# A change to a kernel

A Trainium2 kernel in Tile. Each change is traced through the code before it is run; then its result is given, and at the end why.

## The inputs

From the reference program:

~~~python
D_MODEL = 2048
BATCH = 1
SEQ = 256
DEPTH = 2
C_A = 512
H_B = 16
HEAD_DIM = 64
C_B = H_B * HEAD_DIM
C_C = 512
POOL_WINDOWS = (2, 4, 8, 16)
N_POOL_GROUPS = len(POOL_WINDOWS)
C_G = C_C // N_POOL_GROUPS
MIX_WIDTH = C_A + C_B + C_C
IN_WIDTH = 2 * C_A + 3 * C_B + C_C
CONV_WIDTH = 31
CONV_HALF = CONV_WIDTH // 2
DILATED_PATTERNS = ((128, 1), (512, 4), (2048, 16))
ATTN_BLOCK = 64
ROT_DIM = HEAD_DIM // 4
ROPE_THETA = 500000.0
FFN_HIDDEN = int(math.ceil((8 * D_MODEL / 3) / 256) * 256)
EPS = 1e-6
NEG = -1e30
kernel_name = "hybrid_conv_dilatedattn_pool_encoder"
_drawn_inputs = setup_inputs
def setup_inputs(seed: int = 0) -> dict:
    key = jax.random.key(seed)
    ks = jax.random.split(key, 20)
    f32 = jnp.float32
    def nrm(k, shape, scale):
        return jax.random.normal(k, shape, f32) * scale
    def gain(k, shape):
        return 1.0 + 0.05 * jax.random.normal(k, shape, f32)
    return {
        "x": jax.random.normal(ks[0], (BATCH, SEQ, D_MODEL), f32),
        "w_in": nrm(ks[1], (DEPTH, D_MODEL, IN_WIDTH), D_MODEL ** -0.5),
        "conv_w": nrm(ks[2], (DEPTH, CONV_WIDTH, C_A), CONV_WIDTH ** -0.5),
        "conv_b": nrm(ks[3], (DEPTH, C_A), 0.02),
        "conv_ln_g": gain(ks[4], (DEPTH, C_A)),
        "conv_ln_b": nrm(ks[5], (DEPTH, C_A), 0.02),
        "pool_w": nrm(ks[6], (DEPTH, N_POOL_GROUPS, C_G, C_G), C_G ** -0.5),
        "pool_scale": gain(ks[7], (DEPTH, C_C)),
        "g_mix": gain(ks[8], (DEPTH, MIX_WIDTH)),
        "w_out": nrm(ks[9], (DEPTH, MIX_WIDTH, D_MODEL), MIX_WIDTH ** -0.5),
        "g_pre_mix": gain(ks[10], (DEPTH, D_MODEL)),
        "g_post_mix": gain(ks[11], (DEPTH, D_MODEL)),
        "g_pre_ffn": gain(ks[12], (DEPTH, D_MODEL)),
        "g_post_ffn": gain(ks[13], (DEPTH, D_MODEL)),
        "w_gate": nrm(ks[14], (DEPTH, D_MODEL, FFN_HIDDEN), D_MODEL ** -0.5),
        "w_up": nrm(ks[15], (DEPTH, D_MODEL, FFN_HIDDEN), D_MODEL ** -0.5),
        "w_down": nrm(ks[16], (DEPTH, FFN_HIDDEN, D_MODEL), FFN_HIDDEN ** -0.5),
    }
def setup_inputs(seed=0):
    import zlib
    import numpy as np
    out = dict(_drawn_inputs(seed))
    spreads = {}
    factors = {'conv_ln_b': 4.083}
    for name, (base, spread) in spreads.items():
        noise = np.random.default_rng([zlib.crc32(name.encode()), seed]).standard_normal(out[name].shape)
        drawn = base * np.exp(spread * noise) if base else spread * noise
        out[name] = __import__('jax').numpy.asarray(drawn.astype(out[name].dtype))
    for name, factor in factors.items():
        out[name] = (out[name] * factor).astype(out[name].dtype)
    return out
~~~

## The kernel

This version passes the check below.

~~~python
from contextlib import ExitStack
import concourse.bass as bass
import concourse.tile as tile
from concourse import mybir
from concourse._compat import with_exitstack
F32 = mybir.dt.float32
F32R = mybir.dt.float32r
AF = mybir.ActivationFunctionType
ALU = mybir.AluOpType
AX = mybir.AxisListType
P = 128
S = 256
NT = S // P
D = 2048
KD = D // P
DEPTH = 2
C_A = 512
C_B = 1024
HALF_B = C_B // 2
HD = 64
ROT = 16
NHH = HALF_B // HD
FFN = 5632
CW = 31
CPAD = CW // 2
EPS = 1e-6
NB = 512
WIN_POOL = (2, 4, 8, 16)
LAG = 4
AHEAD = 3
RING = 8
RAW = 4
WARM = 3
@with_exitstack
def hybrid_encoder_kernel(
    ctx: ExitStack,
    tc: tile.TileContext,
    x, w_in, conv_w, conv_b, conv_ln_g, conv_ln_b, pool_w, pool_scale, g_mix,
    w_out, g_pre_mix, g_post_mix, g_pre_ffn, g_post_ffn, w_gate, w_up, w_down,
    c_ident, c_mask, c_rope, c_pool, out,
):
    nc = tc.nc
    ctx.enter_context(tc.manual_schedule())
    cst = ctx.enter_context(tc.tile_pool(name="cst", bufs=1))
    xp = ctx.enter_context(tc.tile_pool(name="xp", bufs=1))
    s4 = ctx.enter_context(tc.tile_pool(name="s4", bufs=23))
    s2 = ctx.enter_context(tc.tile_pool(name="s2", bufs=6))
    sm = ctx.enter_context(tc.tile_pool(name="sm", bufs=3))
    rawp = ctx.enter_context(tc.tile_pool(name="rawp", bufs=RAW))
    hlp = ctx.enter_context(tc.tile_pool(name="hlp", bufs=RING))
    acc0 = ctx.enter_context(tc.tile_pool(name="acc0", bufs=2, space=bass.MemoryType.PSUM))
    acc1 = ctx.enter_context(tc.tile_pool(name="acc1", bufs=2, space=bass.MemoryType.PSUM))
    trp = ctx.enter_context(tc.tile_pool(name="trp", bufs=2, space=bass.MemoryType.PSUM))
    scp = ctx.enter_context(tc.tile_pool(name="scp", bufs=1, space=bass.MemoryType.PSUM))
    pop = ctx.enter_context(tc.tile_pool(name="pop", bufs=1, space=bass.MemoryType.PSUM))
    accp = (acc0, acc1)
    class Job:
        def __init__(self, w, c0, kts, stat, done):
            self.w, self.c0, self.kts, self.stat, self.done = w, c0, kts, stat, done
            self.ps = [None, None]
    groups = []
    segments = []
    def add_jobs(jobs):
        for job in jobs:
            n = len(job.kts)
            for i in range(0, n, 2):
                groups.append((job, i))
    raw_t = {}
    hl_t = {}
    seg_start = {"g": 0, "mix": False}
    ptr = {"dma": 0, "prep": 0}
    def emit_dma(g):
        job, i = groups[g]
        k0 = job.kts[i][0]
        assert job.kts[i + 1][0] == k0 + 1
        t = rawp.tile([P, 2, NB], F32, tag="raw", name="raw")
        nc.sync.dma_start(
            t,
            job.w[k0 * P : (k0 + 2) * P, job.c0 : job.c0 + NB].rearrange(
                "(k p) n -> p k n", p=P
            ),
        )
        raw_t[g] = t
    def emit_prep(g):
        raw = raw_t.pop(g)
        hl = hlp.tile([P, 2, 2, NB], F32R, tag="hl", name="hl")
        if g == 0:
            nc.vector.tensor_copy(hl[:, 0], raw)
        else:
            nc.scalar.activation(hl[:, 0], raw, AF.Copy)
        eng = nc.gpsimd if pool_share(g) else nc.vector
        eng.tensor_tensor(hl[:, 1], raw, hl[:, 0].bitcast(F32), ALU.subtract)
        hl_t[g] = hl
    def pool_share(g):
        o = g - seg_start["g"]
        return seg_start["mix"] and (28 <= o < 60 and o % 4 == 0 or 54 <= o < 60)
    def pump(limit, tail):
        while ptr["prep"] < min(limit, len(groups)) and ptr["prep"] < tail + RING:
            while ptr["dma"] < min(ptr["prep"] + RAW, len(groups)):
                emit_dma(ptr["dma"])
                ptr["dma"] += 1
            emit_prep(ptr["prep"])
            ptr["prep"] += 1
    def emit_mm(g, t):
        job, i = groups[g]
        n = len(job.kts)
        if i == 0:
            job.ps[t] = accp[t].tile([P, NB], F32, tag=f"acc{t}", name=f"acc{t}")
        ps = job.ps[t]
        hl = hl_t[g]
        for j in range(2):
            xh, xl = job.stat(t, job.kts[i + j][1])
            first = i + j == 0
            last = i + j == n - 1
            nc.tensor.matmul(ps, xh, hl[:, 0, j], start=first, stop=False)
            nc.tensor.matmul(ps, xh, hl[:, 1, j], start=False, stop=False)
            nc.tensor.matmul(ps, xl, hl[:, 0, j], start=False, stop=last)
        if t == 1:
            hl_t.pop(g)
        if i + 2 >= n:
            job.ps[t] = None
            job.done(t, ps)
    tasks = []
    clock = {"step": 0}
    def spawn(gen, delay=0):
        tasks.append([clock["step"] + delay, gen])
    def run_tasks():
        i = 0
        while i < len(tasks):
            due, gen = tasks[i]
            if due <= clock["step"]:
                try:
                    w = next(gen)
                    tasks[i][0] = clock["step"] + (w or 1)
                except StopIteration:
                    tasks.pop(i)
                    continue
            i += 1
        clock["step"] += 1
    def rsqrt_mean(ss, n, cols, name):
        tot = ss
        if cols > 1:
            tot = sm.tile([P, 1], F32, tag="tot", name="tot")
            nc.vector.tensor_reduce(tot, ss, AX.X, ALU.add)
        ms = sm.tile([P, 1], F32, tag="ms", name="ms")
        nc.gpsimd.tensor_scalar(ms, tot, 1.0 / n, EPS, ALU.mult, ALU.add)
        rs = sm.tile([P, 1], F32, tag=name, name=name)
        nc.gpsimd.tensor_tensor(rs, ms, half_neg, ALU.pow)
        return rs
    def sumsq(dst, src):
        junk = sm.tile([P, NB], mybir.dt.bfloat16, tag="scratch", name="junk", bufs=1)
        nc.scalar.activation(junk, src, AF.Square, accum_out=dst)
    def transpose4(srcs, dst, gcol):
        pst = trp.tile([P, 4, P], F32, tag="tr", name="tr")
        for j in range(4):
            nc.tensor.transpose(pst[:, j], srcs[j], ident)
        if gcol is None:
            nc.scalar.activation(dst[:, 0], pst, AF.Copy)
            nc.vector.tensor_tensor(dst[:, 1], pst, dst[:, 0].bitcast(F32), ALU.subtract)
        else:
            for j in range(4):
                g = gT[:, gcol + j : gcol + j + 1]
                nc.scalar.activation(dst[:, 0, j], pst[:, j], AF.Copy, scale=g)
            for j in range(4):
                g = gT[:, gcol + j : gcol + j + 1]
                nc.vector.scalar_tensor_tensor(
                    dst[:, 1, j], pst[:, j], g, dst[:, 0, j].bitcast(F32),
                    ALU.mult, ALU.subtract,
                )
    def blocks4(ap):
        return [ap[:, j * P : (j + 1) * P] for j in range(4)]
    def hl_tile(name):
        return s4.tile([P, 2, 4, P], F32R, tag="s4", name=name)
    def buf4(name, shape=(P, NT, NB)):
        return s4.tile(list(shape), F32, tag="s4", name=name)
    xT = {}
    yT = {}
    yB = {}
    fT = {}
    rs_in = {}
    def stat_of(store):
        def stat(t, k):
            tl = store[t, k // 4]
            return tl[:, 0, k % 4], tl[:, 1, k % 4]
        return stat
    def xT_first(t, b):
        d = hl_tile("xT")
        transpose4(blocks4(xt[t, b]), d, 4 * b)
        xT[t, b] = d
    outs = {}
    oss = {}
    gpost = {}
    gpre = {}
    xg = {}
    def load_gain(src, l, dst):
        for h in range(2):
            g = s4.tile([P, 2, NB], F32, tag="s4", name="gain")
            nc.sync.dma_start(
                g, src[l, h * 1024 : (h + 1) * 1024].rearrange("(a n) -> a n", a=2)
                .partition_broadcast(P)
            )
            dst[h] = g
    def out_chunk_final(t, n):
        o = outs[n][:, t]
        if n == 0:
            oss[t] = sm.tile([P, 4], F32, tag=f"oss{t}", name="oss")
        sumsq(oss[t][:, n : n + 1], o)
        if n < 3:
            gain_chunk(t, n)
    def gain_chunk(t, n, eng=nc.gpsimd):
        o = outs[n][:, t]
        eng.tensor_tensor(o, o, gpost[n // 2][:, n % 2], ALU.mult)
    rs_post = {}
    def residual_scale(t):
        rs_post[t] = rsqrt_mean(oss[t], D, 4, f"rsp{t}")
    def x_update(t, n):
        nc.vector.scalar_tensor_tensor(
            xt[t, n], outs[n][:, t], rs_post[t], xt[t, n], ALU.mult, ALU.add
        )
    def x_gain(t, n, eng):
        g = s2.tile([P, NB], F32, tag="s2", name="xg")
        eng.tensor_tensor(g, xt[t, n], gpre[n // 2][:, n % 2], ALU.mult)
        xg[t, n] = g
    def x_store(t, n):
        nc.sync.dma_start(
            out[0, t * P : (t + 1) * P, n * NB : (n + 1) * NB], xt[t, n]
        )
    def xT_next(t, n):
        d = hl_tile("xT")
        transpose4(blocks4(xg.pop((t, n))), d, None)
        xT[t, n] = d
    ssx = {}
    def pre_sumsq(t, ns):
        if 0 in ns:
            ssx[t] = sm.tile([P, 4], F32, tag="ssx", name="ssx")
        for n in ns:
            sumsq(ssx[t][:, n : n + 1], xt[t, n])
    def pre_scale(t):
        ss = ssx[t]
        rs_in[t] = rsqrt_mean(ss, D, 4, f"rsin{t}")
    def mixer_jobs(l):
        st = {}
        bc = {}
        def load_layer():
            st["base"] = clock["step"] - 8
            lnp = s4.tile([P, 2, NB], F32, tag="s4", name="lnp")
            nc.sync.dma_start(lnp[:, 0], conv_ln_g[l].partition_broadcast(P))
            nc.sync.dma_start(lnp[:, 1], conv_ln_b[l].partition_broadcast(P))
            pq = s4.tile([P, 2, NB], F32, tag="s4", name="pq")
            psc = pq[:, 0]
            nc.sync.dma_start(psc, pool_scale[l].partition_broadcast(P))
            pw = pq[:, 1].rearrange("p (g d) -> p g d", g=4)
            nc.sync.dma_start(pw, pool_w[l].rearrange("g c d -> c g d"))
            pm = []
            for t in range(NT):
                m = s4.tile([P, 4, S], F32, tag="s4", name="pm")
                nc.sync.dma_start(m, c_pool[:, t * P : (t + 1) * P].rearrange("g p s -> p g s"))
                pm.append(m)
            bc.update(lnp=lnp, psc=psc, pw=pw, pm=pm)
        def gate_done(t, ps):
            if t == 0:
                st["sig"] = buf4("sig")
            nc.scalar.activation(st["sig"][:, t], ps, AF.Sigmoid, scale=rs_in[t])
        def a_done(t, ps):
            if t == 0:
                st["h"] = buf4("h")
                st["hT"] = buf4("hT", (P, 4, S))
            nc.vector.scalar_tensor_tensor(
                st["h"][:, t], ps, rs_in[t], st["sig"][:, t], ALU.mult, ALU.mult
            )
            spawn(a_transpose(t), 2)
        def a_transpose(t):
            pst = trp.tile([P, 4, P], F32, tag="tr", name="tr")
            for j in range(4):
                nc.tensor.transpose(pst[:, j], st["h"][:, t, j * P : (j + 1) * P], ident)
            nc.scalar.activation(
                st["hT"][:, :, t * P : (t + 1) * P], pst, AF.Copy
            )
            if t == NT - 1:
                spawn(conv_task(), 1)
            return
            yield
        def conv_task():
            acc = buf4("cacc", (P, 4, S))
            n = 0
            for k in [CPAD] + [k for k in range(CW) if k != CPAD]:
                lo, hi = max(0, CPAD - k), min(S, S + CPAD - k)
                for c in range(4):
                    w = cwT[:, c, l * CW + k : l * CW + k + 1]
                    src = st["hT"][:, c, lo + k - CPAD : hi + k - CPAD]
                    if k == CPAD:
                        b = gT[:, G_CB + l * 4 + c : G_CB + l * 4 + c + 1]
                        nc.vector.tensor_scalar(acc[:, c], src, w, b, ALU.mult, ALU.add)
                    else:
                        nc.vector.scalar_tensor_tensor(
                            acc[:, c, lo:hi], src, w, acc[:, c, lo:hi], ALU.mult, ALU.add
                        )
                    n += 1
                    if n % 7 in (0, 3):
                        yield
            yA = buf4("yA")
            st["yA"] = yA
            for t in range(NT):
                yield 2
                pst = trp.tile([P, 4, P], F32, tag="tr", name="tr")
                for c in range(4):
                    nc.tensor.transpose(pst[:, c], acc[:, c, t * P : (t + 1) * P], ident)
                yield
                bs = sm.tile([P, 6], F32, tag="bs", name="bs")
                nc.vector.bn_stats(bs, pst.rearrange("p a b -> p (a b)"))
                mv = sm.tile([P, 2], F32, tag="mv", name="mv")
                nc.vector.bn_aggr(mv, bs)
                ve = sm.tile([P, 1], F32, tag="ve", name="ve")
                nc.gpsimd.tensor_scalar(ve, mv[:, 1:2], EPS, None, ALU.add)
                rstd = sm.tile([P, 1], F32, tag="rstd", name="rstd")
                nc.gpsimd.tensor_tensor(rstd, ve, half_neg, ALU.pow)
                yield
                y = yA[:, t]
                nc.vector.tensor_scalar(
                    y, pst.rearrange("p a b -> p (a b)"), mv[:, 0:1], rstd,
                    ALU.subtract, ALU.mult,
                )
                nc.gpsimd.tensor_tensor(y, y, bc["lnp"][:, 0], ALU.mult)
                nc.gpsimd.tensor_tensor(y, y, bc["lnp"][:, 1], ALU.add)
            yield 1
            for t in range(NT):
                nc.scalar.activation(yA[:, t], yA[:, t], AF.Silu)
            for t in range(NT):
                y = yA[:, t]
                ss = sm.tile([P, 1], F32, tag="ssA", name="ssA")
                sumsq(ss, y)
                rs = rsqrt_mean(ss, C_A, 1, "rsA")
                yield
                nc.scalar.activation(y, y, AF.Copy, scale=rs)
                yield
                d = hl_tile("yTA")
                transpose4(blocks4(y), d, G_MX + l * KD)
                yT[t, 0] = d
        def pool_done(t, ps):
            if t == 0:
                st["u"] = buf4("u")
            nc.scalar.activation(st["u"][:, t], ps, AF.Copy, scale=rs_in[t])
            if t == NT - 1:
                spawn(pool_task(), 2)
        def pool_task():
            pT = buf4("pT", (P, 4, S))
            for hf in range(2):
                pst = trp.tile([P, 2, S], F32, tag="tr", name="tr")
                for gi in range(2):
                    g = 2 * hf + gi
                    for t in range(NT):
                        nc.tensor.matmul(
                            pst[:, gi], st["u"][:, t, g * P : (g + 1) * P],
                            bc["pm"][t][:, g], start=t == 0, stop=t == NT - 1,
                        )
                nc.scalar.activation(pT[:, 2 * hf : 2 * hf + 2], pst, AF.Copy)
                yield
            yC = buf4("yC")
            yield
            for t in range(NT):
                pst = trp.tile([P, 4, P], F32, tag="tr", name="tr")
                for g in range(4):
                    nc.tensor.matmul(
                        pst[:, g], pT[:, g, t * P : (t + 1) * P], bc["pw"][:, g],
                        start=True, stop=True,
                    )
                y = yC[:, t]
                nc.vector.tensor_tensor(
                    y, pst.rearrange("p a b -> p (a b)"), bc["psc"], ALU.mult
                )
                ss = sm.tile([P, 1], F32, tag="ssC", name="ssC")
                sumsq(ss, y)
                rs = rsqrt_mean(ss, C_A, 1, "rsC")
                yield 2
                nc.scalar.activation(y, y, AF.Copy, scale=rs)
                yield
            while clock["step"] < st["base"] + 68:
                yield
            for t in range(NT):
                d = hl_tile("yTC")
                transpose4(blocks4(yC[:, t]), d, G_MX + l * KD + 12)
                yT[t, 3] = d
                yield
        def qk_done(which, hf):
            def done(t, ps):
                if t == 0:
                    st[which, hf] = buf4(which)
                    st[which + "T", hf] = [
                        s4.tile([P, 4, S], F32R, tag="s4", name=which + "T") for _ in range(2)
                    ]
                z = st[which, hf][:, t]
                nc.scalar.activation(z, ps, AF.Copy, scale=rs_in[t])
                zr = z.rearrange("p (h e) -> p h e", e=HD)[:, :, :ROT]
                tab = sm.tile([P, 2, NHH, ROT], F32, tag="scratch", name="rtmp", bufs=1)
                for c in range(2):
                    cb = rope[:, t, c].unsqueeze(1).to_broadcast([P, NHH, ROT])
                    nc.gpsimd.tensor_tensor(tab[:, c], zr, cb, ALU.mult)
                hr = ROT // 2
                nc.gpsimd.tensor_tensor(
                    zr[:, :, :hr], tab[:, 0, :, :hr], tab[:, 1, :, hr:], ALU.subtract
                )
                nc.gpsimd.tensor_tensor(
                    zr[:, :, hr:], tab[:, 0, :, hr:], tab[:, 1, :, :hr], ALU.add
                )
                spawn(qk_transpose(which, hf, t), 3)
            return done
        def qk_transpose(which, hf, t):
            pst = trp.tile([P, 4, P], F32, tag="tr", name="tr")
            for j in range(4):
                nc.tensor.transpose(
                    pst[:, j], st[which, hf][:, t, j * P : (j + 1) * P], ident
                )
            hi, lo = (a[:, :, t * P : (t + 1) * P] for a in st[which + "T", hf])
            nc.scalar.activation(hi, pst, AF.Copy)
            nc.vector.tensor_tensor(lo, pst, hi.bitcast(F32), ALU.subtract)
            return
            yield
        def v_done(hf):
            def done(t, ps):
                if t == 0:
                    st["v", hf] = [
                        s4.tile([P, NT, NB], F32R, tag="s4", name="v") for _ in range(2)
                    ]
                hi, lo = (a[:, t] for a in st["v", hf])
                nc.scalar.activation(hi, ps, AF.Copy, scale=rs_in[t])
                nc.vector.scalar_tensor_tensor(
                    lo, ps, rs_in[t], hi.bitcast(F32), ALU.mult, ALU.subtract
                )
            return done
        def head_task(hf, h):
            qT, kT, v = st["qT", hf], st["kT", hf], st["v", hf]
            pr, r0 = h // 2, (h % 2) * HD
            sc = scp.tile([P, NT, S], F32, tag="sc", name="sc")
            pt = s2.tile([P, NT, S], F32, tag="s2", name="pt")
            mx = sm.tile([P, NT], F32, tag="mx", name="mx")
            den = sm.tile([P, NT], F32, tag="den", name="den")
            for t in range(NT):
                for i, (a, b) in enumerate(((0, 0), (0, 1), (1, 0))):
                    nc.tensor.matmul(
                        sc[:, t], qT[a][r0 : r0 + HD, pr, t * P : (t + 1) * P],
                        kT[b][r0 : r0 + HD, pr], start=i == 0, stop=i == 2,
                    )
            for t in range(NT):
                nc.vector.tensor_tensor_reduce(
                    pt[:, t], sc[:, t], mask[:, (1 - t) * P : (1 - t) * P + S], 1.0, -3.0e38, ALU.add, ALU.max,
                    accum_out=mx[:, t : t + 1],
                )
            nmx = sm.tile([P, NT], F32, tag="nmx", name="nmx")
            nc.gpsimd.tensor_scalar(nmx, mx, -(HD ** -0.5), None, ALU.mult)
            yield
            for t in range(NT):
                nc.scalar.activation(
                    pt[:, t], pt[:, t], AF.Exp, bias=nmx[:, t : t + 1], scale=HD ** -0.5,
                    accum_out=den[:, t : t + 1],
                )
            yield
            rden = sm.tile([P, NT], F32, tag="rden", name="rden")
            nc.vector.reciprocal(rden, den)
            nc.gpsimd.tensor_tensor(
                pt, pt, rden.unsqueeze(2).to_broadcast([P, NT, S]), ALU.mult
            )
            yield 2
            pst = trp.tile([P, NT, S], F32, tag="tr", name="tr")
            for kt in range(NT):
                for t in range(NT):
                    nc.tensor.transpose(
                        pst[:, kt, t * P : (t + 1) * P], pt[:, t, kt * P : (kt + 1) * P], ident
                    )
            pT = [s2.tile([P, NT, S], F32R, tag="s2", name="pT") for _ in range(2)]
            nc.scalar.activation(pT[0], pst, AF.Copy)
            nc.vector.tensor_tensor(pT[1], pst, pT[0].bitcast(F32), ALU.subtract)
            yield 2
            if h % 2 == 0:
                st["po", hf] = pop.tile([P, 2, S], F32, tag="po", name="po")
            po = st["po", hf]
            n = 0
            for kt in range(NT):
                for a, b in ((0, 0), (0, 1), (1, 0)):
                    nc.tensor.matmul(
                        po[:, h % 2], v[a][:, kt, pr * P : (pr + 1) * P], pT[b][:, kt],
                        start=n == 0, stop=n == 5,
                    )
                    n += 1
            if h % 2 == 0:
                return
            if pr == 0:
                yB[hf] = [s4.tile([P, 4, S], F32R, tag="s4", name="yB") for _ in range(2)]
            hi, lo = yB[hf]
            col = G_MX + l * KD + 4 + 4 * hf + pr
            sq = sq_acc
            if (hf, pr) != (0, 0):
                sq = s2.tile([P, S], F32, tag="s2", name="sq")
            rows = [slice(e * HD, (e + 1) * HD) for e in range(2)]
            for e, r in enumerate(rows):
                nc.scalar.activation(
                    hi[r, pr], po[r, e], AF.Copy, scale=gT[r, col : col + 1]
                )
            for e, r in enumerate(rows):
                nc.scalar.activation(sq[r], po[r, e], AF.Square)
            for e, r in enumerate(rows):
                nc.vector.scalar_tensor_tensor(
                    lo[r, pr], po[r, e], gT[r, col : col + 1], hi[r, pr].bitcast(F32),
                    ALU.mult, ALU.subtract,
                )
            if sq is not sq_acc:
                nc.gpsimd.tensor_tensor(sq_acc, sq_acc, sq, ALU.add)
            if hf == 1 and pr == 3:
                yield 2
                ssb = scp.tile([P, NT], F32, tag="sc", name="ssb")
                for t in range(NT):
                    nc.tensor.matmul(
                        ssb[:, t : t + 1], sq_acc[:, t * P : (t + 1) * P], ones,
                        start=True, stop=True,
                    )
                ms = sm.tile([P, NT], F32, tag="msb", name="msb")
                nc.vector.tensor_scalar(ms, ssb, 1.0 / C_B, EPS, ALU.mult, ALU.add)
                rs = sm.tile([P, NT], F32, tag="rsb", name="rsb")
                nc.gpsimd.tensor_tensor(
                    rs, ms, half_neg.to_broadcast([P, NT]), ALU.pow
                )
                for t in range(NT):
                    rs_b[t] = rs[:, t : t + 1]
        rs_b = {}
        def attn_task(hf, pace):
            for h in range(NHH):
                spawn(head_task(hf, h))
                yield pace[h % len(pace)]
        def v_last(hf, pace):
            base = v_done(hf)
            def done(t, ps):
                base(t, ps)
                if t == NT - 1:
                    spawn(attn_task(hf, pace), 1)
            return done
        def k_last(hf, pace):
            base = qk_done("k", hf)
            def done(t, ps):
                base(t, ps)
                if t == NT - 1:
                    spawn(attn_task(hf, pace), 5)
            return done
        kin = [(k, k) for k in range(KD)]
        sx = stat_of(xT)
        q0, k0, v0, p0 = 1024, 2048, 3072, 4096
        wl = w_in[l]
        jobs = [
            Job(wl, C_A, kin, sx, gate_done),
            Job(wl, 0, kin, sx, a_done),
            Job(wl, p0, kin, sx, pool_done),
            Job(wl, q0, kin, sx, qk_done("q", 0)),
            Job(wl, k0, kin, sx, qk_done("k", 0)),
            Job(wl, v0, kin, sx, v_last(0, (1, 2))),
            Job(wl, q0 + HALF_B, kin, sx, qk_done("q", 1)),
            Job(wl, k0 + HALF_B, kin, sx, k_last(1, (1, 2))),
            Job(wl, v0 + HALF_B, kin, sx, v_done(1)),
        ]
        def sy(t, k):
            if 4 <= k < 12:
                hi, lo = (a[:, k % 4, t * P : (t + 1) * P] for a in yB[k // 4 - 1])
                return hi, lo
            tl = yT[t, k // 4]
            return tl[:, 0, k % 4], tl[:, 1, k % 4]
        def ac_done(n):
            def done(t, ps):
                if t == 0:
                    outs[n] = buf4("out")
                nc.scalar.activation(outs[n][:, t], ps, AF.Copy)
            return done
        def b_done(n):
            def done(t, ps):
                o = outs[n][:, t]
                nc.vector.scalar_tensor_tensor(o, ps, rs_b[t], o, ALU.mult, ALU.add)
                out_chunk_final(t, n)
            return done
        ac = [(k, k) for k in (12, 13, 14, 15, 0, 1, 2, 3)]
        bb = [(k, k) for k in range(4, 12)]
        for n in range(4):
            jobs.append(Job(w_out[l], n * NB, ac, sy, ac_done(n)))
        for n in range(4):
            jobs.append(Job(w_out[l], n * NB, bb, sy, b_done(n)))
        return jobs, load_layer
    def ffn_jobs(l):
        sx = stat_of(xT)
        kin = [(k, k) for k in range(KD)]
        sg = {}
        jobs = []
        parts = ((0, 1, 2, 3), (4, 5, 6, 7), (8, 9, 10))
        def gate_done(t, ps):
            sg[t] = s2.tile([P, NB], F32, tag="s2", name="sg")
            nc.scalar.activation(sg[t], ps, AF.Silu, scale=rs_in[t])
        def up_done(c):
            def done(t, ps):
                f = sg.pop(t)
                nc.vector.scalar_tensor_tensor(f, ps, rs_in[t], f, ALU.mult, ALU.mult)
                def tr():
                    d = hl_tile("fT")
                    transpose4(blocks4(f), d, None)
                    fT[t, c] = d
                    return
                    yield
                spawn(tr(), 1)
            return done
        def stat_f(c0):
            def stat(t, k):
                tl = fT[t, c0 + k // 4]
                return tl[:, 0, k % 4], tl[:, 1, k % 4]
            return stat
        def down_done(pi, n):
            def done(t, ps):
                if pi == 0 and t == 0:
                    outs[n] = buf4("out")
                o = outs[n][:, t]
                if pi == 0:
                    nc.scalar.activation(o, ps, AF.Copy)
                else:
                    nc.vector.tensor_tensor(o, ps, o, ALU.add)
                if pi == len(parts) - 1:
                    out_chunk_final(t, n)
            return done
        for pi, cs in enumerate(parts):
            for c in cs:
                jobs.append(Job(w_gate[l], c * NB, kin, sx, gate_done))
                jobs.append(Job(w_up[l], c * NB, kin, sx, up_done(c)))
            kts = [(cs[0] * 4 + k, k) for k in range(4 * len(cs))]
            for n in range(4):
                jobs.append(Job(w_down[l], n * NB, kts, stat_f(cs[0]), down_done(pi, n)))
        return jobs
    seg_info = []
    for l in range(DEPTH):
        jobs, load_layer = mixer_jobs(l)
        a = len(groups)
        add_jobs(jobs)
        seg_info.append(
            (a, len(groups), load_layer, (g_post_mix, l), (g_pre_ffn, l))
        )
        a = len(groups)
        add_jobs(ffn_jobs(l))
        nxt = (g_pre_mix, l + 1) if l + 1 < DEPTH else None
        seg_info.append((a, len(groups), None, (g_post_ffn, l), nxt))
    warm = s2.tile([P, NB], F32, tag="s2", name="warm")
    nc.vector.memset(warm, 0.0)
    tbl = cst.tile([P, 1], F32, name="tbl")
    nc.gpsimd.memset(tbl, 0.0)
    nc.scalar.activation(tbl, tbl, AF.Sigmoid)
    wps = scp.tile([P, NB], F32, tag="sc", name="wps")
    for i in range(WARM):
        nc.tensor.matmul(wps, warm[:, :P], warm, start=True, stop=True)
    half_neg = cst.tile([P, 1], F32, name="half_neg")
    nc.gpsimd.memset(half_neg, -0.5)
    ones = cst.tile([P, 1], F32, name="ones")
    nc.gpsimd.memset(ones, 1.0)
    sq_acc = cst.tile([P, S], F32, name="sq_acc")
    xt = {}
    for t in range(NT):
        for n in range(4):
            xt[t, n] = xp.tile([P, NB], F32, tag=f"x{t}{n}", name=f"x{t}{n}")
    def load_x(t, n):
        nc.sync.dma_start(
            xt[t, n], x[0, t * P : (t + 1) * P, n * NB : (n + 1) * NB]
        )
    ident = cst.tile([P, P], F32, name="ident")
    g0row = s2.tile([P, P], F32, tag="s2", name="g0row")
    nc.sync.dma_start(ident, c_ident)
    nc.scalar.dma_start(g0row[:KD], g_pre_mix[0].rearrange("(k p) -> k p", p=P))
    for n in range(4):
        for t in range(NT):
            load_x(t, n)
            g = 2 * n + t
            if g < RAW:
                emit_dma(g)
    ptr["dma"] = RAW
    G_MX, G_CB, NG = KD, KD + DEPTH * KD, KD + DEPTH * KD + DEPTH * 4
    gT = cst.tile([P, NG], F32, name="gT")
    cwT = cst.tile([P, 4, DEPTH * CW], F32, name="cwT")
    mask = cst.tile([P, 3 * P], F32, name="mask")
    rope = cst.tile([P, NT, 2, ROT], F32, name="rope")
    def setup_gains():
        pst = trp.tile([P, 4, P], F32, tag="tr", name="tr")
        nc.tensor.transpose(pst[:, 0, :KD], g0row[:KD], ident[:KD, :KD])
        nc.vector.tensor_copy(gT[:, :KD], pst[:, 0, :KD])
    rows = {}
    def load_setup():
        grow = s2.tile([P, P], F32, tag="s2", name="grow")
        cwrow = s2.tile([P, C_A], F32, tag="s2", name="cwrow")
        nc.sync.dma_start(grow[: DEPTH * KD], g_mix.rearrange("l (k p) -> (l k) p", p=P))
        nc.sync.dma_start(
            grow[DEPTH * KD : DEPTH * (KD + 4)], conv_b.rearrange("l (k p) -> (l k) p", p=P)
        )
        nc.sync.dma_start(cwrow[: DEPTH * CW], conv_w.rearrange("l k c -> (l k) c"))
        nc.sync.dma_start(rope, c_rope.rearrange("(t p) c r -> p t c r", p=P))
        nc.sync.dma_start(mask, c_mask)
        rows.update(grow=grow, cwrow=cwrow)
    def setup_rest():
        grow = rows["grow"]
        m = DEPTH * (KD + 4)
        pst = trp.tile([P, 4, P], F32, tag="tr", name="tr")
        nc.tensor.transpose(pst[:, 0, :m], grow[:m], ident[:m, :m])
        nc.vector.tensor_copy(gT[:, KD:NG], pst[:, 0, :m])
    def setup_conv():
        cwrow = rows["cwrow"]
        pst = trp.tile([P, 4, P], F32, tag="tr", name="tr")
        n = DEPTH * CW
        for c in range(4):
            nc.tensor.transpose(pst[:, c, :n], cwrow[:n, c * P : (c + 1) * P], ident[:n, :n])
        nc.vector.tensor_copy(cwT, pst[:, :, :n])
    setup_gains()
    for si, (g0, g1, load_layer, post, pre) in enumerate(seg_info):
        n = g1 - g0
        seg_start.update(g=g0, mix=load_layer is not None)
        first_seg = si == 0
        last_seg = si == len(seg_info) - 1
        p1 = g0
        if first_seg:
            pump(g0 + 1, g0)
            xT_first(0, 0)
            xT_first(1, 0)
            pump(g0 + 2, g0)
        for s in range(n + LAG):
            t0 = g0 + s
            t1 = t0 - (1 if first_seg and s < 12 else LAG)
            if 7 <= s < n - 1:
                pump(t0 + 1 + AHEAD, p1)
            if s == n - 22:
                load_gain(*post, gpost)
                if pre is not None:
                    load_gain(*pre, gpre)
            if not last_seg and s == n + LAG - 1:
                xT_next(0, 0)
            if s < n:
                emit_mm(t0, 0)
            if s == n - 1:
                residual_scale(0)
            while p1 < g1 and p1 <= t1:
                emit_mm(p1, 1)
                p1 += 1
            if s == n - 1:
                if last_seg:
                    gain_chunk(0, 3, nc.vector)
                    for c in range(4):
                        x_update(0, c)
                        x_store(0, c)
                else:
                    gain_chunk(0, 3)
                    x_update(0, 0)
                    x_gain(0, 0, nc.vector)
                    x_update(0, 1)
                    x_gain(0, 1, nc.gpsimd)
                    x_update(0, 2)
                    x_gain(0, 2, nc.gpsimd)
                    pump(g1 + AHEAD, p1)
            if s == n + LAG - 1:
                if last_seg:
                    gain_chunk(1, 3, nc.vector)
                    residual_scale(1)
                    o = outs[2][:, 1]
                    nc.scalar.activation(o, o, AF.Copy, scale=rs_post[1])
                    nc.gpsimd.tensor_tensor(xt[1, 2], o, xt[1, 2], ALU.add)
                    for c in (0, 1, 3):
                        x_update(1, c)
                        x_store(1, c)
                    x_store(1, 2)
                else:
                    residual_scale(1)
                    x_update(0, 3)
                    gain_chunk(1, 3)
                    xT_next(0, 1)
            if first_seg:
                if s < 6:
                    xT_first(s % 2, s // 2 + 1)
                    pump(t0 + 3, p1)
                if s == 6:
                    pump(t0 + 4, p1)
                if s == 1:
                    load_setup()
                if s == 8:
                    setup_rest()
                if s == 10:
                    setup_conv()
                if s == 6:
                    pre_sumsq(0, range(4))
                    pre_scale(0)
                if s == 7:
                    pre_sumsq(1, range(4))
                    pre_scale(1)
            else:
                if s == 0:
                    x_update(1, 0)
                    x_gain(1, 0, nc.gpsimd)
                    x_gain(0, 3, nc.gpsimd)
                    pump(t0 + 4, p1)
                    xT_next(0, 2)
                if s == 1:
                    x_update(1, 1)
                    x_gain(1, 1, nc.gpsimd)
                    pump(t0 + 4, p1)
                if s == 2:
                    xT_next(1, 0)
                    x_update(1, 2)
                    x_gain(1, 2, nc.gpsimd)
                if s == 3:
                    xT_next(0, 3)
                    pump(t0 + 3, p1)
                    x_update(1, 3)
                    x_gain(1, 3, nc.gpsimd)
                if s in (4, 5, 6):
                    xT_next(1, s - 3)
                    pump(t0 + 3, p1)
                if s in (5, 6):
                    pre_sumsq(0, (2 * s - 10, 2 * s - 9))
                if s == 6:
                    pre_scale(0)
                if s in (8, 9):
                    pre_sumsq(1, (2 * s - 16, 2 * s - 15))
                if s == 9:
                    pre_scale(1)
            if load_layer is not None and s == 8:
                load_layer()
            run_tasks()
    assert not tasks
_INS = ["x", "w_in", "conv_w", "conv_b", "conv_ln_g", "conv_ln_b", "pool_w", "pool_scale",
        "g_mix", "w_out", "g_pre_mix", "g_post_mix", "g_pre_ffn", "g_post_ffn", "w_gate",
        "w_up", "w_down"]
_OUTS = [((1, 256, 2048), "float32")]
def _constants():
    import numpy as np
    ident = np.eye(P, dtype=np.float32)
    pos = np.arange(S)
    d = np.arange(-P, S)[None, :] - np.arange(P)[:, None]
    cnt = (np.abs(d) <= 64).astype(np.int64) + (d % 4 == 0) + (d % 16 == 0)
    mask = np.where(cnt > 0, 8.0 * np.log(np.maximum(cnt, 1)), -1e30).astype(np.float32)
    half = ROT // 2
    inv = np.float32(500000.0) ** (-np.arange(0, ROT, 2, dtype=np.float32) / np.float32(ROT))
    ang = (pos.astype(np.float32)[:, None] * inv.astype(np.float32)[None, :]).astype(np.float32)
    rope = np.zeros((S, 2, ROT), np.float32)
    for i, f in enumerate((np.cos, np.sin)):
        rope[:, i, :half] = f(ang)
        rope[:, i, half:] = f(ang)
    pool = np.zeros((4, S, S), np.float32)
    for g, win in enumerate(WIN_POOL):
        for q in range(S):
            lo, hi = max(q - win // 2, 0), min(q + win - win // 2, S)
            pool[g, lo:hi, q] = 1.0 / (hi - lo)
            pool[g, q, q] -= 1.0
    return {"c_ident": ident, "c_mask": mask, "c_rope": rope, "c_pool": pool}
def kernel(**inputs):
    import numpy as _np
    import concourse.bacc as _bacc
    import concourse.tile as _tile
    from concourse import mybir as _mybir
    from concourse.bass_utils import run_bass_kernel_spmd as _run
    nc = _bacc.Bacc("TRN2", target_bir_lowering=False, num_devices=1)
    arrays, args = {}, []
    feeds = [(name, inputs[name]) for name in _INS] + list(_constants().items())
    for name, value in feeds:
        a = _np.ascontiguousarray(value)
        arrays[f"in_{name}_dram"] = a
        args.append(nc.dram_tensor(f"in_{name}_dram", a.shape, _mybir.dt.from_np(a.dtype), kind="ExternalInput").ap())
    for i, (shape, dtype) in enumerate(_OUTS):
        dt = _mybir.dt.from_np(_np.dtype(dtype))
        args.append(nc.dram_tensor(f"out_{i}_dram", shape, dt, kind="ExternalOutput").ap())
    with _tile.TileContext(nc) as tc:
        hybrid_encoder_kernel(tc, *args)
    r = _run(nc, [arrays], core_ids=[0])
    return r.results[0]["out_0_dram"]
~~~

## The check

Each version is built for the chip and then run in the instruction-level simulator with its race detector on. The run must end, and the outputs must be finite and agree with the reference within bounds. A version can fail by a data race, a semaphore race, a deadlock, NaN or inf, wrong values, a read of memory that it has not written, or a refusal by the build. The simulator fills memory that was never written with NaN and refuses most reads of bytes that still belong to an earlier tile. Tile gives a tile its slot at its first write; tiles of one tag take their slots in the order in which the code first writes them, while other ready work may be reordered; a deadlock over slots is found when the kernel is built. The race detector takes semaphore waits and drains, with what follows from them, as order. Queue order serves between TensorE's matmuls and transposes, except in the row-tile case below; on another engine it does not order a compute instruction's write after an earlier compute instruction's read, whatever the distance. It also counts as data races, when nothing orders them, two engines on one PSUM bank and 32-partition quadrant, reads included; two matmuls from different row tiles of one tiling mode into one bank and quadrant; and two Pool instructions in which different Q7 cores both read or both write the same 16 partitions, the cores being counted from each operand's start partition. A wait on an engine's compute instruction covers its earlier compute instructions. Most reads of SBUF or PSUM bytes last written under another tensor's name are refused, padding included.

## Change 1, to the kernel above

~~~diff
--- before.py
+++ after.py
@@ -27,6 +27,8 @@
 NB = 512
 WIN_POOL = (2, 4, 8, 16)
 LAG = 4
+LEAD = 3
+OPEN = 6
 AHEAD = 3
 RING = 8
 RAW = 4
@@ -43,7 +45,7 @@
     ctx.enter_context(tc.manual_schedule())
     cst = ctx.enter_context(tc.tile_pool(name="cst", bufs=1))
     xp = ctx.enter_context(tc.tile_pool(name="xp", bufs=1))
-    s4 = ctx.enter_context(tc.tile_pool(name="s4", bufs=23))
+    s4 = ctx.enter_context(tc.tile_pool(name="s4", bufs=22))
     s2 = ctx.enter_context(tc.tile_pool(name="s2", bufs=6))
     sm = ctx.enter_context(tc.tile_pool(name="sm", bufs=3))
     rawp = ctx.enter_context(tc.tile_pool(name="rawp", bufs=RAW))
@@ -190,8 +192,6 @@
     outs = {}
     oss = {}
     gpost = {}
-    gpre = {}
-    xg = {}
     def load_gain(src, l, dst):
         for h in range(2):
             g = s4.tile([P, 2, NB], F32, tag="s4", name="gain")
@@ -217,17 +217,13 @@
         nc.vector.scalar_tensor_tensor(
             xt[t, n], outs[n][:, t], rs_post[t], xt[t, n], ALU.mult, ALU.add
         )
-    def x_gain(t, n, eng):
-        g = s2.tile([P, NB], F32, tag="s2", name="xg")
-        eng.tensor_tensor(g, xt[t, n], gpre[n // 2][:, n % 2], ALU.mult)
-        xg[t, n] = g
     def x_store(t, n):
         nc.sync.dma_start(
             out[0, t * P : (t + 1) * P, n * NB : (n + 1) * NB], xt[t, n]
         )
-    def xT_next(t, n):
+    def xT_next(t, n, gcol):
         d = hl_tile("xT")
-        transpose4(blocks4(xg.pop((t, n))), d, None)
+        transpose4(blocks4(xt[t, n]), d, gcol + 4 * n)
         xT[t, n] = d
     ssx = {}
     def pre_sumsq(t, ns):
@@ -625,17 +621,19 @@
             for n in range(4):
                 jobs.append(Job(w_down[l], n * NB, kts, stat_f(cs[0]), down_done(pi, n)))
         return jobs
+    G_MX, G_CB = KD, KD + DEPTH * KD
+    G_FF = G_CB + DEPTH * 4
+    G_PM = G_FF + DEPTH * KD
+    NG = G_PM + (DEPTH - 1) * KD
     seg_info = []
     for l in range(DEPTH):
         jobs, load_layer = mixer_jobs(l)
         a = len(groups)
         add_jobs(jobs)
-        seg_info.append(
-            (a, len(groups), load_layer, (g_post_mix, l), (g_pre_ffn, l))
-        )
+        seg_info.append((a, len(groups), load_layer, (g_post_mix, l), G_FF + l * KD))
         a = len(groups)
         add_jobs(ffn_jobs(l))
-        nxt = (g_pre_mix, l + 1) if l + 1 < DEPTH else None
+        nxt = G_PM + l * KD if l + 1 < DEPTH else None
         seg_info.append((a, len(groups), None, (g_post_ffn, l), nxt))
     warm = s2.tile([P, NB], F32, tag="s2", name="warm")
     nc.vector.memset(warm, 0.0)
@@ -669,7 +667,6 @@
             if g < RAW:
                 emit_dma(g)
     ptr["dma"] = RAW
-    G_MX, G_CB, NG = KD, KD + DEPTH * KD, KD + DEPTH * KD + DEPTH * 4
     gT = cst.tile([P, NG], F32, name="gT")
     cwT = cst.tile([P, 4, DEPTH * CW], F32, name="cwT")
     mask = cst.tile([P, 3 * P], F32, name="mask")
@@ -686,13 +683,21 @@
         nc.sync.dma_start(
             grow[DEPTH * KD : DEPTH * (KD + 4)], conv_b.rearrange("l (k p) -> (l k) p", p=P)
         )
+        r = DEPTH * (KD + 4)
+        nc.sync.dma_start(
+            grow[r : r + DEPTH * KD], g_pre_ffn.rearrange("l (k p) -> (l k) p", p=P)
+        )
+        r += DEPTH * KD
+        nc.sync.dma_start(
+            grow[r : NG - KD], g_pre_mix[1:].rearrange("l (k p) -> (l k) p", p=P)
+        )
         nc.sync.dma_start(cwrow[: DEPTH * CW], conv_w.rearrange("l k c -> (l k) c"))
         nc.sync.dma_start(rope, c_rope.rearrange("(t p) c r -> p t c r", p=P))
         nc.sync.dma_start(mask, c_mask)
         rows.update(grow=grow, cwrow=cwrow)
     def setup_rest():
         grow = rows["grow"]
-        m = DEPTH * (KD + 4)
+        m = NG - KD
         pst = trp.tile([P, 4, P], F32, tag="tr", name="tr")
         nc.tensor.transpose(pst[:, 0, :m], grow[:m], ident[:m, :m])
         nc.vector.tensor_copy(gT[:, KD:NG], pst[:, 0, :m])
@@ -704,28 +709,41 @@
             nc.tensor.transpose(pst[:, c, :n], cwrow[:n, c * P : (c + 1) * P], ident[:n, :n])
         nc.vector.tensor_copy(cwT, pst[:, :, :n])
     setup_gains()
+    def trailing(s, n, first_seg):
+        if s >= n:
+            return s - LEAD - LAG
+        if s >= n - LEAD:
+            return n - LEAD - LAG - 1
+        if first_seg:
+            return s - (1 if s < 12 else LAG)
+        if s < OPEN + 3:
+            return -1 if s < OPEN else 2 * (s - OPEN)
+        return s - LAG
+    col = None
     for si, (g0, g1, load_layer, post, pre) in enumerate(seg_info):
         n = g1 - g0
         seg_start.update(g=g0, mix=load_layer is not None)
         first_seg = si == 0
         last_seg = si == len(seg_info) - 1
         p1 = g0
+        end = n + LEAD + LAG
         if first_seg:
             pump(g0 + 1, g0)
             xT_first(0, 0)
             xT_first(1, 0)
             pump(g0 + 2, g0)
-        for s in range(n + LAG):
+        for s in range(end):
             t0 = g0 + s
-            t1 = t0 - (1 if first_seg and s < 12 else LAG)
+            t1 = g0 + trailing(s, n, first_seg)
             if 7 <= s < n - 1:
                 pump(t0 + 1 + AHEAD, p1)
             if s == n - 22:
                 load_gain(*post, gpost)
-                if pre is not None:
-                    load_gain(*pre, gpre)
-            if not last_seg and s == n + LAG - 1:
-                xT_next(0, 0)
+            if not last_seg:
+                if s == end - 2:
+                    xT_next(0, 0, pre)
+                if s == end - 1:
+                    xT_next(0, 1, pre)
             if s < n:
                 emit_mm(t0, 0)
             if s == n - 1:
@@ -733,23 +751,13 @@
             while p1 < g1 and p1 <= t1:
                 emit_mm(p1, 1)
                 p1 += 1
-            if s == n - 1:
-                if last_seg:
+            if last_seg:
+                if s == n - 1:
                     gain_chunk(0, 3, nc.vector)
                     for c in range(4):
                         x_update(0, c)
                         x_store(0, c)
-                else:
-                    gain_chunk(0, 3)
-                    x_update(0, 0)
-                    x_gain(0, 0, nc.vector)
-                    x_update(0, 1)
-                    x_gain(0, 1, nc.gpsimd)
-                    x_update(0, 2)
-                    x_gain(0, 2, nc.gpsimd)
-                    pump(g1 + AHEAD, p1)
-            if s == n + LAG - 1:
-                if last_seg:
+                if s == end - 1:
                     gain_chunk(1, 3, nc.vector)
                     residual_scale(1)
                     o = outs[2][:, 1]
@@ -759,11 +767,23 @@
                         x_update(1, c)
                         x_store(1, c)
                     x_store(1, 2)
-                else:
+            else:
+                if s == n - 1:
+                    gain_chunk(0, 3)
+                    x_update(0, 0)
+                    x_update(0, 1)
+                if s == n:
+                    pump(g1 + 2, p1)
+                if s == n + 1:
+                    x_update(0, 2)
+                if s == n + 2:
+                    x_update(0, 3)
+                    pump(g1 + 3, p1)
+                if s == end - 2:
+                    pump(g1 + 4, p1)
+                if s == end - 1:
                     residual_scale(1)
-                    x_update(0, 3)
                     gain_chunk(1, 3)
-                    xT_next(0, 1)
             if first_seg:
                 if s < 6:
                     xT_first(s % 2, s // 2 + 1)
@@ -783,28 +803,14 @@
                     pre_sumsq(1, range(4))
                     pre_scale(1)
             else:
-                if s == 0:
-                    x_update(1, 0)
-                    x_gain(1, 0, nc.gpsimd)
-                    x_gain(0, 3, nc.gpsimd)
-                    pump(t0 + 4, p1)
-                    xT_next(0, 2)
-                if s == 1:
-                    x_update(1, 1)
-                    x_gain(1, 1, nc.gpsimd)
-                    pump(t0 + 4, p1)
-                if s == 2:
-                    xT_next(1, 0)
-                    x_update(1, 2)
-                    x_gain(1, 2, nc.gpsimd)
-                if s == 3:
-                    xT_next(0, 3)
-                    pump(t0 + 3, p1)
-                    x_update(1, 3)
-                    x_gain(1, 3, nc.gpsimd)
-                if s in (4, 5, 6):
-                    xT_next(1, s - 3)
-                    pump(t0 + 3, p1)
+                if s in (0, 2):
+                    xT_next(0, 2 + s // 2, col)
+                if s < 4:
+                    x_update(1, s)
+                if 4 <= s < 8:
+                    xT_next(1, s - 4, col)
+                if s < 7:
+                    pump(t0 + 1 + AHEAD, p1)
                 if s in (5, 6):
                     pre_sumsq(0, (2 * s - 10, 2 * s - 9))
                 if s == 6:
@@ -816,6 +822,7 @@
             if load_layer is not None and s == 8:
                 load_layer()
             run_tasks()
+        col = pre
     assert not tasks
 _INS = ["x", "w_in", "conv_w", "conv_b", "conv_ln_g", "conv_ln_b", "pool_w", "pool_scale",
         "g_mix", "w_out", "g_pre_mix", "g_post_mix", "g_pre_ffn", "g_post_ffn", "w_gate",
~~~

### Trace

1. The diff, in order.
 - `LEAD = 3`, `OPEN = 6`: constants for the trailing t=1 stream.
 - Pool `s4`: `bufs=23` becomes `bufs=22` (4 KiB slots).
 - `gpre`, `xg`, `x_gain` removed: two `s4` gain tiles and the `s2` tag's `xg` tiles go.
 - `xT_next(t, n, gcol)`: transposes `xt[t, n]` itself and applies `gT` columns `gcol + 4 * n`.
 - `G_FF`, `G_PM`, `NG`: `gT` widens; `seg_info` carries a column.
 - `load_setup`: two more DMAs into `grow`; `setup_rest` transposes `m = NG - KD` rows.
 - `trailing`, `end`: new step count and t=1 schedule; `pump` calls, `x_update` and `xT_next` move.
 - `col = pre` carries the column into the next segment.

2. Gain columns. KD=16: G_MX=16, G_CB=48, G_FF=56, G_PM=88, NG=104, so m=88. Rows of `grow`: g_mix 0–31, conv_b 32–39, g_pre_ffn 40–71, g_pre_mix[1:] 72–87. All 88 are written before `nc.tensor.transpose(pst[:, 0, :m], grow[:m], ident[:m, :m])`, and `gT[:, KD:NG]` takes 88 columns. The last FFN column read is 56+16+15=87, and the layer-1 mixer reads 88–103. Closed.

3. `trailing` at the opening of a later segment. s=0..5 give -1, s=6 gives 0, s=7 gives 2, s=8 gives 4, s=9 gives 5. t=1 group 0 at s=6 reads xT[1,0], written at s=4. Group 2 at s=7 reads xT[1,1] from s=5, group 4 at s=8 reads xT[1,2] from s=6, and group 6 at s=10 reads xT[1,3] from s=7. For t=0, xT[0,2] is written at s=0 and read at s=4; xT[0,3] is written at s=2 and read at s=6. `pre_scale(1)` at s=9 precedes the first t=1 `done` at s=11. Closed.

4. `trailing` at the close. s=n-4 gives n-8, s=n-3..n-1 hold n-8, s=n gives n-7, and s=n+6=end-1 gives n-1. Does the `hl` ring of 8 hold? At s=n-3, p1=n-7, so `ptr["prep"] < tail + RING` stops at n+1, with groups n-7..n live: eight. Group n-1 is prepared by the pump at s=n-4 (p1=n-8, bound n). At s=n, p1=n-6, and `pump(g1 + 2, p1)` reaches n+1. At s=n+5, p1=n-1 and g1+4 fits. In the next segment at s=5, p1=g0 and prep stops at g0+8; s=6 raises that to g0+9 before group 8 is needed. No prep runs past a live slot.

5. Residual order. x_update(0,0) and (0,1) at s=n-1 precede `xT_next` at end-2 and end-1; x_update(0,2) at n+1 and x_update(0,3) at n+2 precede s=0 and s=2 of the next segment. `residual_scale(1)` at end-1 follows the last t=1 `out_chunk_final`; x_update(1,s) for s<4 precedes xT_next(1, s-4). Tile supplies the waits from program order. Values agree.

6. Slots of `s4`: is 22 enough? The boundary loses two gain tiles, but the largest live set must be formed in the mixer, where t1 = s-4. FFN peak: 8 xT, 8 fT, 4 outs, about 20.
 Mixer, all counted by segment step:
 - `a_done(1)` falls at s=19, `a_transpose` at 21, `conv_task` starts at 22. It makes 124 operations; n%7 in (0,3) gives 17+18=35 yields, the last at s=56. hT is last read at 57. Then `yield 2` to 59 (transpose), 60 (bn_stats), 61: `nc.vector.tensor_scalar(y, pst...` first writes yA.
 - `v_last(0)`: t=1 at s=51, attention at 52. Heads 0–7 start at 52, 53, 55, 56, 58, 59, 61, 62. Head 1 reaches its yB write at 53+6=59. Head 7 reads qT/kT of half 0 at 62, and its v use comes at 68.
 - q of half 1: t=0 at s=55, its transpose writes both qT tiles at 58; t=1 at s=59, its transpose reads q at 62.
 - pool: u, pm, pT and pq are finished by 35; yC lives until 69.

7. Live tiles in program order at the yA write, s=61: xT 8 (the last v job still reads every chunk, groups 64–71), lnp 1, cacc 1 (read until 63), yC 1, qT half 0 two, kT half 0 two, v half 0 two, q half 1 one, qT half 1 two, yB half 0 two. That is 22. yA is the 23rd. The old `bufs=23` fits this exactly; 22 does not. The deleted `gpre` tiles were never live here, since they were loaded at s=n-22=82 and used up by s=3.

8. Can the yA write simply wait for a release? The earliest ones come at s=62: q after `qk_transpose("q",1,1)`, or qT/kT of half 0 after head 7's scores. The VectorE instruction holding the yA write stands ahead of these on its queue:
 - head 6's `tensor_tensor_reduce` (s=61), which frees the only `sc` bank; head 7's scores need that bank.
 - head 4's `pT[1]` subtraction (s=62), which frees a `tr` bank. The task list runs head 4 (spawned at 58) before the q transpose (spawned at 59).
 `trp` has two slots. One holds `conv_task`'s `pst`, which the yA write itself reads. The other goes to head 4. The q transpose therefore needs a `tr` bank that only VectorE work behind the yA write, or the yA write itself, gives back. The Trainium skill's page PSUM — Partial Sum Buffer describes the VectorE queue as strict FIFO, so once emitted in this order the instruction cannot be overtaken.

9. The escape would be a builder that moves head 4's subtraction, or head 6's reduction, ahead of the stalled yA write. The kernel enters `tc.manual_schedule()`, whose body is not printed. If the written order is kept on VectorE, the cycle closes: yA slot, q transpose, tr bank, VectorE, yA. If ready work is moved across it, the stall lasts one step and clears, because no other `s4` tile is first written before k at 63.

10. Remaining places. `s2` loses users. `gT` grows by 192 bytes while `s4` gives back 4 KiB, so space is not at risk. ScalarE's scale from `gT` and the two-input VectorE form read one PSUM tensor each, as `xT_first` does. No fault there.

11. Weighing: the arithmetic of gains, ring and residuals closes. The only fault found is 23 live tiles against 22 slots at s=61 of the first mixer, with a circular wait through `tr` and `sc` on a VectorE queue kept in written order. It is met when the kernel is built. The doubt is whether the builder may reorder around the stalled write. The forecast is a slot deadlock.

Verdict before the run: it deadlocks (chance of passing: 32 in 100).

### Result

The version deadlocked.

~~~text
DeadlockException: Deadlock detected!
Tile yA_1641 (needed by I-1828, InstTensorScalarPtr from kernel.py::315) is waiting for a slot of tag 's4' of pool 's4' (bufs=22); all of that tag's slots are held by cacc_717, kT_1139, kT_1140, lnp_462, qT_1541, qT_1542, qT_915, qT_916, q_1540, v_1333, v_1334, xT_145, xT_159, xT_185, xT_217, xT_257, xT_288, xT_319, xT_350, yB_1738, yB_1739, yC_933.
Tile raw_1918 (needed by I-1919, InstDMACopy from kernel.py::79) is waiting for a slot of tag 'raw' (without tag= or offset=, a tile's tag is its name) of pool 'rawp' (bufs=4); all of that tag's slots are held by raw_1704, raw_1771, raw_1811, raw_1855.
Tile tr_1895 (needed by I-1896, InstMatmult from kernel.py::406) is waiting for a slot of tag 'tr' (without tag= or offset=, a tile's tag is its name) of pool 'trp' (bufs=2); all of that tag's slots are held by tr_1727, tr_1886.
If the tiles on a line above must be live at the same time, raise bufs= for their tag or give some of them another tag.
  line 868, in kernel: with _tile.TileContext(nc) as tc:
~~~

## Trying a fix

Steps 7 and 8 found it: I-1828 needs `yA_1641` as the 23rd `s4` tile. The message lists 22 holders; `tr_1895` waits for a slot of the full `tr` tag. `bufs=22` is the fault. A repair supplies slot 23, and small tiles must pay for the wider `gT`.

~~~diff
--- before.py
+++ after.py
@@ -46,5 +46,5 @@
     cst = ctx.enter_context(tc.tile_pool(name="cst", bufs=1))
     xp = ctx.enter_context(tc.tile_pool(name="xp", bufs=1))
-    s4 = ctx.enter_context(tc.tile_pool(name="s4", bufs=22))
+    s4 = ctx.enter_context(tc.tile_pool(name="s4", bufs=23))
     s2 = ctx.enter_context(tc.tile_pool(name="s2", bufs=6))
     sm = ctx.enter_context(tc.tile_pool(name="sm", bufs=3))
@@ -204,5 +204,5 @@
         o = outs[n][:, t]
         if n == 0:
-            oss[t] = sm.tile([P, 4], F32, tag=f"oss{t}", name="oss")
+            oss[t] = sm.tile([P, 4], F32, tag=f"oss{t}", name="oss", bufs=1)
         sumsq(oss[t][:, n : n + 1], o)
         if n < 3:
@@ -509,7 +509,7 @@
                         start=True, stop=True,
                     )
-                ms = sm.tile([P, NT], F32, tag="msb", name="msb")
+                ms = sm.tile([P, NT], F32, tag="msb", name="msb", bufs=1)
                 nc.vector.tensor_scalar(ms, ssb, 1.0 / C_B, EPS, ALU.mult, ALU.add)
-                rs = sm.tile([P, NT], F32, tag="rsb", name="rsb")
+                rs = sm.tile([P, NT], F32, tag="rsb", name="rsb", bufs=1)
                 nc.gpsimd.tensor_tensor(
                     rs, ms, half_neg.to_broadcast([P, NT]), ALU.pow
~~~

With 23 slots `yA` takes the free one, as in the passing kernel; the boundaries need at most about 20. The wider `gT` costs 192 bytes per partition. Single slots for `oss0`, `oss1`, `msb` and `rsb` return 256, so the total stays below the passing kernel's. Each of those tiles is last read before its tag's next first write. The remaining risk is a fault in the new boundary order that the build deadlock hid, which looks small. Chance of passing: 88 in 100.

The patched version passed the check.

The run confirms that 23 `s4` slots end the deadlock and that no further fault shows; nothing was run on a chip. The patch cures the fault and gives up only the change's 4 KiB slot saving. The three `bufs=1` lines free 256 bytes, but no run tested them alone: "small tiles must pay for the wider `gT`" is not shown. They make a tag's next write wait for the old tile's last reader.

## Why change 1 failed

The deciding rule comes from the message and the check's text: a tile gets its slot at its first write, and waits while all slots of its tag are held. Here the work that would free one stands behind the waiting write or needs a bank that only such work gives back. Before the change, `bufs=23` exactly covered the peak in the first mixer, so the write of `yA` never had to wait for a slot freed by work written after it.

On a chip. The build stops while the instructions are being ordered, so no program exists and nothing reaches a chip.

The trace in hindsight. The first forecast was right. Step 7 decided it, and its count of live tiles held, kind by kind. The result settles the doubt in step 9: the builder did not move past the stalled yA write the work that would have freed a slot. Step 8 rested on a guess about that order; the message shows both `tr` banks held and a third `tr` tile waiting, but does not name which VectorE instruction would free them.

Step 10, "`s4` gives back 4 KiB, so space is not at risk", holds for the version traced, at 22 slots. In the patched version the 4 KiB is taken again while the 192 bytes of `gT` growth stay, against 256 bytes returned by the single slots. Whether 23 slots fit without those was not run.

To carry over. When a change lowers `bufs` of a shared tag because some tiles were removed, count the live tiles at every peak of that tag, not only where the removed tiles lived, and check whether the first write that finds no slot stands ahead, on its engine's queue, of the work that would free one or of anything that this work needs.
